# A change to a kernel

A Trainium2 kernel in Tile. Each change is traced through the code before it is run; then its result is given, and at the end why.

## The inputs

From the reference program:

~~~python
D_MODEL = 1024
BATCH = 1
SEQ = 512
DEPTH = 1
ML_HEADS = 4
ML_HEAD_DIM = 128
ML_WIDTH = ML_HEADS * ML_HEAD_DIM
ML_CHUNK = 128
CONV_WIDTH = 4
ATT_Q_HEADS = 8
ATT_KV_HEADS = 2
ATT_HEAD_DIM = 64
ATT_WIDTH = ATT_Q_HEADS * ATT_HEAD_DIM
ATT_KV_WIDTH = ATT_KV_HEADS * ATT_HEAD_DIM
WINDOW = 128
ROPE_THETA = 10000.0
D_MIX = ML_WIDTH + ATT_WIDTH
COL_SIZES = (2 * ML_WIDTH, ML_WIDTH, ML_WIDTH, ML_HEADS, ML_HEADS, ATT_WIDTH, ATT_KV_WIDTH, ATT_KV_WIDTH)
SPLIT_POINTS = tuple(sum(COL_SIZES[:i + 1]) for i in range(len(COL_SIZES) - 1))
D_IN_PROJ = sum(COL_SIZES)
N_GROUPS = 4
EXPERTS_PER_GROUP = 8
N_EXPERTS = N_GROUPS * EXPERTS_PER_GROUP
TOP_K_INNER = 2
D_EXPERT = 256
LN_EPS = 1e-5
ALPHA = (2.0 * DEPTH) ** 0.25
BETA = (8.0 * DEPTH) ** -0.25
kernel_name = "hymba_mlstm_swa_hiermoe_deepnorm"
~~~

The reference program's inputs, by name, type and shape:

~~~text
x: float32 [1, 512, 1024]
w_in: float32 [1, 1024, 2824]
conv_w: float32 [1, 4, 1024]
conv_b: float32 [1, 1024]
mlstm_gate_bias: float32 [1, 2, 4]
mlstm_norm_w: float32 [1, 512]
attn_sinks: float32 [1, 8]
w_out: float32 [1, 1024, 1024]
ln1_w: float32 [1, 1024]
ln1_b: float32 [1, 1024]
w_group_router: float32 [1, 1024, 4]
b_group_router: float32 [1, 4]
w_expert_router: float32 [1, 1024, 32]
b_expert_router: float32 [1, 32]
w_exp_gate: float32 [1, 32, 1024, 256]
w_exp_up: float32 [1, 32, 1024, 256]
w_exp_down: float32 [1, 32, 256, 1024]
ln2_w: float32 [1, 1024]
ln2_b: float32 [1, 1024]
~~~

## The kernel

This version passes the check below. Parts that the changes do not touch are left out, as marked.

~~~python
from itertools import chain
import numpy as np
import concourse.bass as bass
import concourse.tile as tile
from concourse import mybir
from concourse._compat import with_exitstack
from concourse.masks import make_identity
F32 = mybir.dt.float32
F32R = mybir.dt.float32r
BF16 = mybir.dt.bfloat16
F16 = mybir.dt.float16
I32 = mybir.dt.int32
U32 = mybir.dt.uint32
AF = mybir.ActivationFunctionType
OP = mybir.AluOpType
AX = mybir.AxisListType
ENG = mybir.EngineType
T = 512
DM = 1024
NCH = 4
P = 128
DIN = 2824
NE = 32
DE = 256
CAP = 64
NBLK = 48
ALPHA = 2.0 ** 0.25
EPS = 1e-5
BIG = 200000.0
SLOT = 1056
N0, NM, NR, NX = 12, 18, 10, 0
XPAIRS = 1
NV = 2
def ap_of(src, offset, dims):
    return bass.AP(tensor=src.tensor, offset=src.offset + offset, ap=dims)
@with_exitstack
def layer_kernel(ctx, tc, x, w_in, conv_w, conv_b, gate_bias, norm_w, sinks, w_out, ln1_w, ln1_b,
                 w_gr, b_gr, w_er, b_er, w_gate, w_up, w_down, ln2_w, ln2_b, cos_t, sin_t, out,
                 dbg=None):
    nc = tc.nc
    V, A, G, TE, SP = nc.vector, nc.scalar, nc.gpsimd, nc.tensor, nc.sync
    C = ctx.enter_context(tc.tile_pool(name="consts", bufs=1))
    W = ctx.enter_context(tc.tile_pool(name="small", bufs=2))
    PS = ctx.enter_context(tc.tile_pool(name="psum", bufs=1, space=bass.MemoryType.PSUM))
    DR = ctx.enter_context(tc.tile_pool(name="dram", bufs=1, space=bass.MemoryType.DRAM))
    ctx.enter_context(tc.manual_schedule(engines={ENG.SP}))
    pools = {}
    def open_pool(key, n, size, side):
        cm = tc.tile_pool(name=key, bufs=n, side=side, reuse_waits="tile")
        pools[key] = (cm, cm.__enter__(), size)
    def close_pool(key):
        pools.pop(key)[0].__exit__(None, None, None)
    def slot(name, dt=F32, pool="mix"):
        _, p_, n = pools[pool]
        return p_.tile([P, n], dt, tag="s", name=name)
    free = []
    def open_ring(key, n, side):
        open_pool(key, n, DM, side)
        free.extend([key] * n)
    def rslot(name):
        key = free.pop(0)
        return slot(name, pool=key)[:, :DM], key
    open_ring("ring0", N0, "left")
    open_pool("mix", NM, SLOT, "left")
    open_pool("wr", NR, SLOT, "left")
    open_pool("xt", 8, DM, "right")
    def bank(name, n=512, tag="m"):
        return PS.tile([P, n], F32, tag=tag, name=name, bufs={"m": 4, "t": 2, "pj": 2}[tag])
    def show(name, ap):
        if dbg is not None and name in dbg:
            SP.dma_start(dbg[name], ap)
    x2 = x.rearrange("b s d -> (b s) d")
    o2 = out.rearrange("b s d -> (b s) d")
    win = w_in[0]
    yd = DR.tile([2 * T, DM], F32, name="yd")
    COLS = [(2048, 264), (2312, 256), (2568, 256)] + [(256 * i, 256) for i in range(8)]
    raws = {}
    def load_w(i):
        c0, n = COLS[i]
        r = []
        for h in range(2):
            t = slot("wraw", pool="wr")[:, :4 * n].rearrange("p (j n) -> p j n", j=4)
            SP.dma_start(t, ap_of(win, h * 512 * DIN + c0, [[DIN, P], [P * DIN, 4], [1, n]]))
            r.append(t)
        raws[i] = r
    xc = []
    for c in range(NCH):
        t = slot("xc")[:, :DM]
        SP.dma_start(t, x2[c * P:(c + 1) * P])
        xc.append(t)
        if c == 0:
            load_w(0)
    ident = C.tile([P, P], F32, name="ident")
    make_identity(nc, ident)
    def bload(t, src, n):
        G.dma_start(t, ap_of(src, 0, [[0, P], [1, n]]))
        return t
    gbias = bload(C.tile([P, 8], F32, name="gbias"), gate_bias, 8)
    def par(*steps):
        steps = list(steps)
        while steps:
            for g in list(steps):
                if next(g, True):
                    steps.remove(g)
    def split(hi, lo, src, eng=V):
        A.activation(hi, src, AF.Copy)
        eng.tensor_tensor(lo, src, hi, op=OP.subtract)
    def mm3(o, lh, ll, rh, rl, start, stop):
        TE.matmul(o, lh, rh, start=start, stop=False)
        TE.matmul(o, ll, rh, start=False, stop=False)
        TE.matmul(o, lh, rl, start=False, stop=stop)
    def rsqrt(o, v, n):
        G.tensor_scalar(o, v, EPS, None, op0=OP.add)
        G.tensor_tensor(o, o, mhalf[:, 0:n], op=OP.pow)
    def ln_apply(xin, st, w, b, xo):
        mv = W.tile([P, 2], F32, name="lnmv")
        V.bn_aggr(mv, st)
        rs = W.tile([P, 1], F32, name="lnrs")
        rsqrt(rs, mv[:, 1:2], 1)
        for h in range(2):
            hs = slice(h * 512, (h + 1) * 512)
            V.scalar_tensor_tensor(xin[:, hs], xin[:, hs], mv[:, 0:1], w[:, hs], op0=OP.subtract,
                                   op1=OP.mult)
            V.scalar_tensor_tensor(xo[:, hs], xin[:, hs], rs, b[:, hs], op0=OP.mult, op1=OP.add)
    xh = [slot("xh", F32R, "xt").rearrange("p (j n) -> p j n", j=2) for _ in range(4)]
    xl = [slot("xl", F32R, "xt").rearrange("p (j n) -> p j n", j=2) for _ in range(4)]
    def x_t(c):
        for g in range(2):
            p_ = bank("xt", tag="t").rearrange("p (j n) -> p j n", j=4)
            for j in range(4):
                k = g * 4 + j
                TE.transpose(p_[:, j], xc[c][:, k * P:(k + 1) * P], ident)
            for h in range(2):
                q = g * 2 + h
                split(xh[q][:, :, c * P:(c + 1) * P], xl[q][:, :, c * P:(c + 1) * P],
                      p_[:, 2 * h:2 * h + 2])
    ws = {}
    def split_w(i):
        raw = raws.pop(i)
        n = COLS[i][1]
        r = []
        for h in range(2):
            hi = slot("wh", F32R, "wr")[:, :4 * n].rearrange("p (j n) -> p j n", j=4)
            lo = slot("wl", F32R, "wr")[:, :4 * n].rearrange("p (j n) -> p j n", j=4)
            split(hi, lo, raw[h])
            r.append((hi, lo))
        ws[i] = r
    def xs_mm(o, i, c):
        for j in range(8):
            hi, lo = ws[i][j // 4]
            cs = slice(c * P, (c + 1) * P)
            mm3(o, xh[j // 2][:, j % 2, cs], xl[j // 2][:, j % 2, cs], hi[:, j % 4], lo[:, j % 4],
                j == 0, j == 7)
    tq = {}
# ... lines 155 to 157 left out
    gates = C.tile([P, NCH, 8], F32, name="gates")
    def unit_att(i, c):
# ... lines 160 to 167 left out
        elif i == 1:
            A.copy(tq[c][:, off:off + n], p_[:, :n])
        else:
            A.copy(tq[c][:, off:648], p_[:, :648 - off])
            A.copy(av[:, c], p_[:, 648 - off:n])
    qk = [slot("qk")[:, :DM].rearrange("p (j n) -> p j n", j=2) for _ in range(4)]
    def qk_of(m):
        return qk[m // 2][:, m % 2]
    def unit_qk(m):
        i, half = 3 + m // 2, m % 2
# ... lines 178 to 191 left out
        V.scalar_tensor_tensor(qk_of(m), th, 1.0, acc, op0=OP.add, op1=OP.mult)
# ... lines 193 to 196 left out
    def unit_v(i, h):
        hf = i - 7
        p_ = bank("pj", tag="pj").rearrange("p (c n) -> p c n", c=2)
        for a in range(2):
            xs_mm(p_[:, a], i, 2 * h + a)
        A.copy(va[h][:, :, 2 * hf:2 * hf + 2, 0:128], p_.rearrange("p c (h d) -> p c h d", h=2))
    def unit_o(i, h):
        hf = i - 9
        hs = slice(hf * 256, (hf + 1) * 256)
        p_ = bank("pj", tag="pj").rearrange("p (c n) -> p c n", c=2)
        for a in range(2):
            xs_mm(p_[:, a], i, 2 * h + a)
        A.activation(og[h][:, :, hs], p_, AF.Tanh, scale=0.5)
        V.scalar_tensor_tensor(og[h][:, :, hs], og[h][:, :, hs], 1.0,
                               nw[:, None, hs].to_broadcast([P, 2, 256]), op0=OP.add, op1=OP.mult)
# ... lines 212 to 222 left out
        cs = cosd[:, c].rearrange("p (t d) -> p t d", t=2)
# ... lines 224 to 236 left out
    def att_t(c):
        s = rq[c]
        p_ = bank("qt", tag="t").rearrange("p (j n) -> p j n", j=4)
        for j in range(4):
            TE.transpose(p_[:, j], s[:, j * P:(j + 1) * P], ident)
        A.copy(attT[c // 2][:, c % 2], p_)
        p2 = bank("kt", tag="t").rearrange("p (j n) -> p j n", j=4)
        for v in range(2):
            TE.transpose(p2[:, v], s[:, 512 + v * P:512 + (v + 1) * P], ident)
        A.copy(kT[:, :, c * P:(c + 1) * P], p2[:, 0:2])
    def att_s(c, v):
        if v == 0:
            pr[c] = slot("pr")[:, :DM].rearrange("p (h n) -> p h n", h=8)
            den[c] = W.tile([P, 5, 8], F32, name="den")
# ... lines 251 to 282 left out
    def att_p(c, v):
        p_ = bank("pt", tag="t").rearrange("p (h n) -> p h n", h=4)
        for h in range(4):
            TE.transpose(p_[:, h], pr[c][:, 4 * v + h], ident)
        t = slot("pT")[:, :DM].rearrange("p (t h n) -> p t h n", t=2, h=4)
        pT[c, v] = t
        V.tensor_mul(t[:, 1], p_, triu[:, None].to_broadcast([P, 4, P]))
        if c:
            V.tensor_mul(t[:, 0], p_, kprev[:, None].to_broadcast([P, 4, P]))
    def att_o(c):
        p_ = bank("av")
        for t in ((0, 1) if c else (1,)):
            for v in range(2):
                TE.matmul(p_[64 * v:64 * v + 64], av[:, c - 1 + t, 64 * v:64 * v + 64],
                          pT[c, v][:, t].rearrange("p h n -> p (h n)"),
                          start=(t == 0 or c == 0), stop=(t == 1))
        A.copy(attT[c // 2][:, c % 2], p_.rearrange("p (g n) -> p g n", g=4))
# ... lines 300 to 305 left out
    mcol = C.tile([P, 4], F32, name="mcol")
    tok = C.tile([P, 4, NCH, 4], F32, name="tok")
    dec = C.tile([P, NCH, 4], F32, name="dec")
    V.memset(mcol, 0.0)
    def gates_lf():
        f = gates[:, :, 4:8]
        u = W.tile([P, NCH, 4], F32, name="glf")
        V.scalar_tensor_tensor(u, f, -1.0, f, op0=OP.mult, op1=OP.min)
        A.activation(u, u, AF.Exp)
        A.activation(u, u, AF.Ln, bias=1.0)
        V.scalar_tensor_tensor(lfp[:, :, 0:4], f, 0.0, u, op0=OP.min, op1=OP.subtract)
        V.tensor_copy(ip[:, :, 0:4], gates[:, :, 0:4])
    def gates_rows():
        l2 = lfp.rearrange("p c h -> p (c h)")
        p_ = bank("gr", tag="t")
        TE.matmul(p_[:, 0:P], l2, triu, start=True, stop=True)
        TE.matmul(p_[:, P:2 * P], ip.rearrange("p c h -> p (c h)"), ident, start=True, stop=False)
        TE.matmul(p_[:, P:2 * P], l2, ntriu, start=False, stop=True)
        ab, ta = row[0], row[1]
        V.tensor_copy(ab, p_[:, 0:P])
        V.tensor_copy(ta, p_[:, P:2 * P])
        cm = row[2]
        V.tensor_tensor_scan(cm, ta, ta, -3e38, op0=OP.max, op1=OP.max)
        for c in range(NCH - 1):
            r = slice(32 * c, 32 * c + 4)
            V.scalar_tensor_tensor(mcol[32 * c + 32:32 * c + 36, 0:1], cm[r, P - 1:P], mcol[r, 0:1],
                                   ab[r, P - 1:P], op0=OP.max, op1=OP.add)
        V.tensor_scalar(cm, cm, mcol[:, 0:1], None, op0=OP.max)
        V.tensor_scalar(mcol[:, 1:2], cm[:, P - 1:P], -1.0, None, op0=OP.mult)
        V.tensor_tensor(ab, ab, cm, op=OP.add)
        A.activation(row[3], cm, AF.Exp, bias=mcol[:, 0:1], scale=-1.0)
        A.activation(row[4], ab, AF.Exp, scale=-1.0)
        A.activation(row[5], ta, AF.Exp, bias=mcol[:, 1:2])
        A.activation(mcol[:, 2:3], mcol[:, 0:1], AF.Exp, bias=mcol[:, 1:2])
        V.tensor_scalar(cm, cm, -1.0, None, op0=OP.mult)
    def gates_tok():
        p_ = bank("gt", tag="t").rearrange("p (q n) -> p q n", q=4)
        for q, r in enumerate((1, 3, 4, 5)):
            TE.transpose(p_[:, q], row[r], ident)
        V.tensor_copy(tok, p_.rearrange("p q (c h) -> p q c h", c=NCH)[:, :, :, 0:4])
        V.tensor_scalar(tok[:, 3], tok[:, 3], 0.25 * 128.0 ** -0.5, None, op0=OP.mult)
        p2 = bank("gd", tag="t")
        TE.matmul(p2[:, 0:P], mcol[:, 2:3].to_broadcast([P, P]), ident, start=True, stop=True)
        V.tensor_copy(dec, p2[:, 0:P].rearrange("p (c h) -> p c h", c=NCH)[:, :, 0:4])
    st = {}
    hml = {}
    def ml_w(c):
        p_ = bank("mw").rearrange("p (h n) -> p h n", h=4)
        TE.matmul(p_, identb, negm[:, None].to_broadcast([P, 4, P]), start=True, stop=False)
        for h in range(4):
            r = 32 * c + h
            TE.matmul(p_[:, h], ident[:, r:r + 1].to_broadcast([P, P]), row[2], start=False, stop=h == 3)
        st[c] = slot("st")[:, :DM].rearrange("p (t h n) -> p t h n", t=2, h=4)
        for h in range(4):
            A.activation(st[c][:, 0, h], p_[:, h], AF.Exp, bias=tok[:, 0, c, h:h + 1])
    def ml_s(c):
        p_ = bank("ms").rearrange("p (h n) -> p h n", h=4)
        cs = slice(c * P, (c + 1) * P)
        for h in range(4):
            TE.matmul(p_[:, h], qk_of(4 + h)[:, cs], qk_of(h)[:, cs], start=True, stop=True)
        V.scalar_tensor_tensor(st[c][:, 0], p_, 0.25 * 128.0 ** -0.5, st[c][:, 0], op0=OP.mult,
                               op1=OP.mult)
        if c < NCH - 1:
            p2 = bank("mk", tag="t").rearrange("p (h n) -> p h n", h=4)
            for h in range(4):
                TE.transpose(p2[:, h], qk_of(4 + h)[:, cs], ident)
            for h in range(4):
                A.activation(st[c][:, 1, h], p2[:, h], AF.Copy, scale=tok[:, 3, c, h:h + 1])
    def ml_n(c):
        cs = slice(c * P, (c + 1) * P)
        vc = va[c // 2][:, c % 2]
        if c % 2 == 0:
# ... lines 378 to 380 left out
        sm = W.tile([P, 4, 4], F32, name="mls")
        for g in range(2):
            pi = bank("ni")[:, 0:258].rearrange("p (h d) -> p h d", h=2)
            for a in range(2):
                h = 2 * g + a
                TE.matmul(pi[:, a], st[c][:, 0, h], vc[:, h], start=True, stop=True)
            if c:
                pc = bank("nc")[:, 0:258].rearrange("p (h d) -> p h d", h=2)
                for a in range(2):
                    h = 2 * g + a
                    TE.matmul(pc[:, a], qk_of(h)[:, cs], cst[:, h], start=True, stop=True)
                for a in range(2):
                    h = 2 * g + a
                    A.activation(num[:, h], pc[:, a], AF.Copy, scale=tok[:, 1, c, h:h + 1])
                V.tensor_add(num[:, 2 * g:2 * g + 2], num[:, 2 * g:2 * g + 2], pi)
            else:
                A.copy(num[:, 2 * g:2 * g + 2], pi)
        V.scalar_tensor_tensor(sm[:, 0], num[:, :, 128], -1.0, num[:, :, 128], op0=OP.mult, op1=OP.max)
        V.tensor_max(sm[:, 0], sm[:, 0], tok[:, 2, c])
        V.reciprocal(sm[:, 0], sm[:, 0])
        V.tensor_mul(hc, num[:, :, 0:128], sm[:, 0, :, None].to_broadcast([P, 4, P]))
        bs = W.tile([P, 4, 6], F32, name="mlb")
        mv = W.tile([P, 4, 2], F32, name="mlmv")
        for h in range(4):
            V.bn_stats(bs[:, h], hc[:, h])
            V.bn_aggr(mv[:, h], bs[:, h])
        rsqrt(sm[:, 1], mv[:, :, 1], 4)
        for h in range(4):
            V.tensor_scalar(hc[:, h], hc[:, h], mv[:, h, 0:1], sm[:, 1, h:h + 1], op0=OP.subtract,
                            op1=OP.mult)
    def ml_g(c):
        hc = hml[c // 2][:, c % 2].rearrange("p h d -> p (h d)")
        V.tensor_mul(hc, hc, og[c // 2][:, c % 2])
    def ml_c(c):
        vc = va[c // 2][:, c % 2]
        for g in range(2):
            pu = bank("nu")[:, 0:258].rearrange("p (h d) -> p h d", h=2)
            for a in range(2):
                h = 2 * g + a
                TE.matmul(pu[:, a], st[c][:, 1, h], vc[:, h], start=True, stop=True)
            for a in range(2):
                h = 2 * g + a
                if c:
                    V.scalar_tensor_tensor(cst[:, h], cst[:, h], dec[:, c, h:h + 1], pu[:, a],
                                           op0=OP.mult, op1=OP.add)
                else:
                    V.tensor_copy(cst[:, h], pu[:, a])
    def load_part(e, i):
        src = (w_gate, w_up, w_down)[i // 2][0]
        a = src[e] if isinstance(e, int) else src[bass.ds(e, 1)].rearrange("o k n -> (o k) n")
        t, key = rslot("we")
        keys.append(key)
        if i >= 4:
            SP.dma_start(t, a.rearrange("(p j) n -> p j n", p=P)[:, i - 4])
        else:
            t = t.rearrange("p (j n) -> p j n", j=4)
            SP.dma_start(t, a.rearrange("(p j) n -> p j n", p=P)[:, 4 * (i % 2):4 * (i % 2) + 4])
        return t
    keys = []
    def release(p, down):
        free.extend(keys[12 * p + 8:12 * p + 12] if down else keys[12 * p:12 * p + 8])
    loads = [(p, i, b) for p in range(16) for i in range(6) for b in range(2)]
    pairs = {p: ([], []) for p in range(16)}
    def prefetch(n):
        while loads and n > 0:
            p, i, b = loads.pop(0)
            pairs[p][b].append(load_part(2 * p + b, i))
            n -= 1
    def load_pair(es):
        r = ([], [])
        for i in range(6):
            for b in range(2):
                r[b].append(load_part(es[b], i))
        return r
    def need(i):
        if i not in raws:
            load_w(i)
        split_w(i)
    with tc.manual_schedule(engines={ENG.PE, ENG.DVE, ENG.Activation}):
        x_t(0)
        need(0)
        x_t(1)
        for c in range(NCH):
            unit_att(0, c)
            if c < 2:
                x_t(c + 2)
    identb = C.tile([P, P], BF16, name="identb")
    G.tensor_copy(identb, ident)
    onesb = C.tile([P, P], BF16, name="onesb")
    G.memset(onesb, 1.0)
    def tri(name, mult, op, dt=F32, val=1.0, fill=0.0):
        t = C.tile([P, P], F32, name=name) if dt == F32 else W.tile([P, P], F32, name="trif", bufs=1)
        G.memset(t, val)
        G.affine_select(t, t, pattern=[[mult, P]], compare_op=op, fill=fill, base=0,
                        channel_multiplier=-mult)
        if dt == F32:
            return t
        u = C.tile([P, P], dt, name=name)
        G.tensor_copy(u, t)
        return u
    sink = bload(C.tile([P, 8], F32, name="sink"), sinks, 8)
    csn = slot("csn")
# ... lines 483 to 486 left out
    cw = C.tile([P, 4, 8], F32, name="cw")
    for j in range(4):
        G.dma_start(cw[:, j], ap_of(conv_w, j * DM, [[1, P], [P, 8]]))
    cb = C.tile([P, 8], F32, name="cb")
    G.dma_start(cb, ap_of(conv_b, 0, [[1, P], [P, 8]]))
    triu = tri("triu", 1, OP.is_ge)
    ktri = tri("ktri", -1, OP.is_ge, I32)
    negm = tri("negm", 1, OP.is_ge, BF16, val=0.0, fill=-1e30)
    stril = tri("stril", 1, OP.is_gt, BF16)
    ntriu = C.tile([P, P], F32, name="ntriu")
    G.tensor_scalar(ntriu, triu, -1.0, None, op0=OP.mult)
    kprev = C.tile([P, P], F32, name="kprev")
    G.tensor_scalar(kprev, triu, -1.0, 1.0, op0=OP.mult, op1=OP.add)
    nw = bload(csn[:, 512:1024], norm_w, 512)
    G.tensor_scalar(nw, nw, 0.5, None, op0=OP.mult)
    rw = C.tile([P, 8, 36], F32, name="rw")
    G.dma_start(rw[:, :, 0:4], ap_of(w_gr, 0, [[4, P], [4 * P, 8], [1, 4]]))
    G.dma_start(rw[:, :, 4:36], ap_of(w_er, 0, [[32, P], [32 * P, 8], [1, 32]]))
    rb = C.tile([P, 36], F32, name="rb")
    G.dma_start(rb[:, 0:4], ap_of(b_gr, 0, [[0, P], [1, 4]]))
    G.dma_start(rb[:, 4:36], ap_of(b_er, 0, [[0, P], [1, 32]]))
    mhalf = C.tile([P, 4], F32, name="mhalf")
    G.memset(mhalf, -0.5)
    iot = C.tile([P, 2 * P], F32, name="iot")
    G.iota(iot, pattern=[[1, 2 * P]], base=0, channel_multiplier=0, allow_small_or_imprecise_dtypes=True)
    iot64 = C.tile([P, 7], F32, name="iot64")
    G.iota(iot64, pattern=[[64, 7]], base=64, channel_multiplier=0, allow_small_or_imprecise_dtypes=True)
    destc = C.tile([P, NCH, 2], F32, name="destc")
    G.iota(destc, pattern=[[P, NCH], [T, 2]], base=1, channel_multiplier=1,
           allow_small_or_imprecise_dtypes=True)
    for i in (1, 2):
        need(i)
# ... lines 519 to 542 left out
    units += [(i, unit_o, (i, h)) for i in (9, 10) for h in range(2)]
    for u, (i, f, a) in enumerate(units):
        if i not in ws:
            need(i)
# ... lines 547 to 553 left out
    def load_wo(kt):
        t = slot("wo", pool="wr")[:, :DM]
        if kt < 4:
            SP.dma_start(t, wo[kt * P:(kt + 1) * P])
        else:
            for v in range(2):
                SP.dma_start(t[64 * v:64 * v + 64], ap_of(wo, (512 + v * 256 + (kt - 4) * 64) * DM,
                                                          [[DM, 64], [1, DM]]))
        pool = "wr" if kt >= 4 else "wo"
        hi = slot("woh", F32R, pool)[:, :DM]
        lo = slot("wol", F32R, pool)[:, :DM]
        split(hi, lo, t, V if kt >= 4 else G)
        wos[kt] = (hi, lo)
    x1, x1h, x1l, amh, mlm, pys = [], [], [], {}, {}, {}
    def pair_of(d, c, name):
        if c // 2 not in d:
            d[c // 2] = [slot(name, F32R)[:, :DM].rearrange("p (c k n) -> p c k n", c=2, k=4)
                         for _ in range(2)]
        return [t[:, c % 2] for t in d[c // 2]]
    def att_split(c):
        hi, lo = pair_of(amh, c, "ams")
        split(hi, lo, attT[c // 2][:, c % 2])
    def ml_split(c):
        p_ = bank("mt", tag="t").rearrange("p (h n) -> p h n", h=4)
        for h in range(4):
            TE.transpose(p_[:, h], hml[c // 2][:, c % 2, h], ident)
        hi, lo = pair_of(mlm, c, "mls")
        split(hi, lo, p_)
    def out_mm(c, att, halves=(0, 1)):
        hi, lo = pair_of(amh if att else mlm, c, "")
        if att:
            pys[c] = [bank("py", tag="pj" if c == 2 else "m") for _ in range(2)]
        for h in halves:
            hs = slice(h * 512, (h + 1) * 512)
            for k in range(4):
                wh, wl = wos[4 * att + k]
                mm3(pys[c][h], hi[:, k], lo[:, k], wh[:, hs], wl[:, hs], bool(att) and k == 0,
                    not att and k == 3)
    def vec(name, src, t=None):
        t = slot(name)[:, :DM] if t is None else t
        SP.dma_start(t, ap_of(src, 0, [[0, P], [1, DM]]))
        return t
    ohs = C.tile([P, NCH, NE], BF16, name="ohs")
    rsc = slot("rsc")
    oh = rsc[:, 768:1024].rearrange("p (c k e) -> p c k e", c=NCH, k=2)
    rank = C.tile([P, NCH, 2], F32, name="rank")
    idf = C.tile([P, NCH, 2], F32, name="idf")
    cola = C.tile([P, NCH, 2], F32, name="cola")
    cwt = C.tile([P, NCH, 2], F32, name="cwt")
    gl8s = [C.tile([P, 8], F32, name=f"gl8{i}") for i in range(NCH)]
# ... lines 604 to 606 left out
    def norm_a(c, halves=(0, 1)):
        xc_ = x1[c]
        if c not in n1:
            n1[c] = (W.tile([P, 2, 6], F32, name="lnst"), W.tile([P, 4], F32, name="lnmv"))
        s6, mv = n1[c]
        for h in halves:
            hs = slice(h * 512, (h + 1) * 512)
            V.scalar_tensor_tensor(xc_[:, hs], xc_[:, hs], ALPHA, pys[c][h], op0=OP.mult, op1=OP.add)
            V.bn_stats(s6[:, h], xc_[:, hs])
        if 1 in halves:
            V.bn_aggr(mv[:, 0:2], s6)
            rsqrt(mv[:, 2:3], mv[:, 1:2], 1)
# ... lines 619 to 637 left out
    def x1_split(c):
        v = x1[c].rearrange("p (q j) -> p j q", j=8)
        x1h.append(slot("x1h", F32R)[:, :DM].rearrange("p (j q) -> p j q", j=8))
        x1l.append(slot("x1l", F32R)[:, :DM].rearrange("p (j q) -> p j q", j=8))
        split(x1h[c], x1l[c], v, G)
    xts = {}
    def route_t(c):
        xt = slot("x1T")[:, :DM].rearrange("p (j n) -> p j n", j=8)
        xts[c] = xt
        for g in range(2):
            p_ = bank("rt", tag="t").rearrange("p (j n) -> p j n", j=4)
            for j in range(4):
                k = 4 * g + j
                TE.transpose(p_[:, j], x1[c][:, k * P:(k + 1) * P], ident)
            A.copy(xt[:, 4 * g:4 * g + 4], p_)
    pls = {}
    def route_m(c):
        pls[c] = bank("lg")
        for j in range(8):
            TE.matmul(pls[c][:, 0:36], xts[c][:, j], rw[:, j], start=j == 0, stop=j == 7)
    rds = {}
    def route_d(c):
        lg = W.tile([P, 36], F32, name="lg", bufs=4)
# ... lines 661 to 665 left out
        gm = W.tile([P, 8], F32, name="gm", bufs=4)
        gi = W.tile([P, 8], U32, name="gi")
# ... lines 668 to 671 left out
        r = W.tile([P, 12], F32, name="rr", bufs=4)
        V.tensor_copy(r[:, 3:4], gi[:, 0:1])
        yield
        og_ = W.tile([P, 4], F32, name="ohg")
# ... lines 676 to 680 left out
        ev = W.tile([P, 8], F32, name="ev", bufs=4)
        ix = W.tile([P, 8], U32, name="ix")
# ... lines 683 to 687 left out
        yield
        V.tensor_tensor(oh[:, c], iot[:, None, 0:NE].to_broadcast([P, 2, NE]),
                        idf[:, c, :, None].to_broadcast([P, 2, NE]), op=OP.is_equal)
        yield
        V.tensor_add(ohs[:, c], oh[:, c, 0], oh[:, c, 1])
        yield
        rds[c] = (r, gm, ev)
    def route_w(c):
# ... lines 696 to 698 left out
        ex = W.tile([P, 4], F32, name="rex")
# ... lines 700 to 704 left out
        yield
        V.tensor_scalar(r[:, 9:10], r[:, 8:9], 1.0, None, op0=OP.add)
        yield
        V.reciprocal(r[:, 9:10], r[:, 9:10])
# ... lines 709 to 715 left out
    def route_r(c):
        pk = bank("rk")
        TE.matmul(pk[:, 0:NE], stril, ohs[:, c], start=True, stop=c == 0)
        for b in range(c):
            TE.matmul(pk[:, 0:NE], onesb, ohs[:, b], start=False, stop=b == c - 1)
        t2 = W.tile([P, 2, NE], F32, name="rkt")
        V.tensor_mul(t2, oh[:, c], pk[:, None, 0:NE].to_broadcast([P, 2, NE]))
        yield
        V.tensor_reduce(rank[:, c], t2, axis=AX.X, op=OP.add)
        yield
        V.scalar_tensor_tensor(cola[:, c], idf[:, c], float(CAP), rank[:, c], op0=OP.mult, op1=OP.add)
        yield
        u = W.tile([P, 2], F32, name="over")
# ... lines 729 to 731 left out
        yield
    def hot_tiles():
        return (slot("oh")[:, :DM].rearrange("p (c s) -> p c s", c=NCH),
                slot("ohr", F32R)[:, :DM].rearrange("p (c s) -> p c s", c=NCH))
    def hot(ts, c, col):
        V.tensor_scalar(ts[0][:, c], iot, col[:, 0:1], None, op0=OP.is_equal)
        yield
        V.scalar_tensor_tensor(ts[1][:, c], iot, col[:, 1:2], ts[0][:, c], op0=OP.is_equal, op1=OP.add)
        yield
    def pick(p_, j2, o, c, g, n=2):
        for s, w in enumerate((x1h, x1l)):
            TE.matmul(p_[:, j2, 0:P * n], w[c][:, 2 * g + j2], o[:, c, 0:P * n], start=c == 0 and s == 0 and j2 == 0,
                      stop=c == NCH - 1 and s == 1 and j2 == 1)
    def pick_out(xs, p_, g, n=2):
        d = xs[g // 2][:, 2 * (g % 2):2 * (g % 2) + 2, 0:P * n]
        if g % 2:
            V.tensor_copy(d, p_[:, :, 0:P * n])
        else:
            A.copy(d, p_[:, :, 0:P * n])
    def xs_tiles():
        return [slot("xs")[:, :DM].rearrange("p (j n) -> p j n", j=4) for _ in range(2)]
    def hots(p):
        ts, steps = hots_of(p)
        par(steps)
        return ts[1]
    def hots_of(p):
        ts = hot_tiles()
        def steps():
            t = W.tile([P, 8], F32, name="pcol")
            V.tensor_scalar(t, cola.rearrange("p c k -> p (c k)") if p < 16 else q[:, 6], -float(P * p),
                            None, op0=OP.add)
            yield
            for c in range(NCH):
                yield from hot(ts, c, t[:, 2 * c:2 * c + 2])
        return ts, steps()
    def pairs_x(o, n):
        xs = xs_tiles()
        for g in range(4):
            p_ = bank("xp", tag="t").rearrange("p (j n) -> p j n", j=2)
            for j in range(2):
                for c in range(NCH):
                    pick(p_, j, o, c, g, n)
            pick_out(xs, p_, g, n)
        return xs
    oh0 = None
    def first_hot(c):
        nonlocal oh0
        if c == 0:
            oh0 = hot_tiles()
        return hot(oh0, c, cola[:, c])
    xp0 = []
    def first_pick(c):
        if c == 0:
            xp0.extend(bank("xp", tag=t).rearrange("p (j n) -> p j n", j=2) for t in ("pj", "pj", "m", "m"))
        for g in range(4):
            for j in range(2):
                pick(xp0[g], j, oh0[1], c, g)
    NP = 16 + XPAIRS
    def pair_gu(xs, b, wa, wb):
        pg = bank("pg")
        for u in range(2):
            for j in range(8):
                for ab, w in enumerate((wa, wb)):
                    TE.matmul(pg[64 * ab:64 * ab + 64, 256 * u:256 * u + 256],
                              xs[j // 4][:, j % 4, P * b + 64 * ab:P * b + 64 * ab + 64], w[2 * u + j // 4][:, j % 4],
                              start=j == 0, stop=j == 7)
        return pg
    def pair_h(pg):
        h = slot("hid")[:, 0:DE]
        A.activation(h, pg[:, 0:256], AF.Silu)
        V.tensor_mul(h, h, pg[:, 256:512])
        return h
    def dn_mm(h, wa, wb):
        ph = bank("ph", tag="t")[:, 0:256].rearrange("p (j n) -> p j n", j=2)
        hv = h.rearrange("p (q j) -> p j q", j=2)
        for j in range(2):
            TE.transpose(ph[:, j], hv[:, j], ident)
        ht = slot("ht")[:, 0:256].rearrange("p (j n) -> p j n", j=2)
        V.tensor_copy(ht, ph)
        py = [bank("yo"), bank("yo")]
        for u in range(2):
            for j in range(2):
                for ab, w in enumerate((wa, wb)):
                    TE.matmul(py[u][64 * ab:64 * ab + 64], ht[:, j, 64 * ab:64 * ab + 64],
                              w[4 + j][:, 512 * u:512 * u + 512], start=j == 0, stop=j == 1)
        return py
    def put(ys, si):
        G.indirect_dma_start(out=yd[:, :], out_offset=bass.IndirectOffsetOnAxis(ap=si, axis=0),
                             in_=ys, in_offset=None, bounds_check=2 * T - 1, oob_is_err=False)
    def pair_dn(h, wa, wb, si, cs):
        py = dn_mm(h, wa, wb)
        ys = slot("ys")[:, :DM]
        A.activation(ys[:, 0:512], py[0], AF.Copy, scale=cs)
        V.tensor_scalar(ys[:, 512:1024], py[1], cs, None, op0=OP.mult)
        put(ys, si)
    q = C.tile([P, 7, 8], F32, name="slq")
    rk8 = rank.rearrange("p c k -> p (c k)")
    id8 = idf.rearrange("p c k -> p (c k)")
    idxs = C.tile([P, NBLK // 2], I32, name="idxs")
    eid = C.tile([1, 16], I32, name="eid")
    nxp = C.tile([1, 1], I32, name="nxp")
    xcn = C.tile([NE, 10], F32, name="xcn")
    xi = C.tile([P, NE], F32, name="xi")
    xb = C.tile([P, NE], F32, name="xb")
    tv = C.tile([P, 2, NBLK // 2], F32, name="tv")
    cws = C.tile([P, NBLK // 2], F32, name="cws")
    tabs = []
    def slots_a():
        pn = bank("cnt")
        for c in range(NCH):
            TE.matmul(pn[0:NE, 0:1], ohs[:, c], onesb[:, 0:1], start=c == 0, stop=c == NCH - 1)
        V.tensor_copy(xcn[:, 8:9], pn[0:NE, 0:1])
        yield
        V.tensor_scalar(xcn[:, 0:7], iot64[0:NE], xcn[:, 8:9], None, op0=OP.is_lt)
        yield
        V.tensor_reduce(xcn[:, 9:10], xcn[:, 0:7], axis=AX.X, op=OP.add)
        yield
    def slots_b():
        ohr = slot("ohrk")[:, 0:512].rearrange("p (a e) -> p a e", a=8)
        ohb = slot("ohbk")[:, 0:768].rearrange("p (a t e) -> p a t e", a=8, t=2)
        c8 = cwt.rearrange("p c k -> p (c k)")
        tabs.extend((ohr, ohb))
        px = bank("xcum")
        xcb = xcn[:, 9:10].to_broadcast([NE, P])
        TE.matmul(px[:, 0:NE], xcb, triu[0:NE, 0:NE], start=True, stop=True)
        V.tensor_copy(xi, px[:, 0:NE])
        yield
        TE.matmul(px[:, 64:64 + NE], xcb, ident[0:NE, 0:NE], start=True, stop=True)
        V.tensor_sub(xb, xi, px[:, 64:64 + NE])
        yield
        o8 = oh.rearrange("p c k e -> p (c k) e")
        tmp = rsc[:, 0:256].rearrange("p (a e) -> p a e", a=8)
        V.tensor_mul(tmp, o8, xb[:, None].to_broadcast([P, 8, NE]))
        yield
        V.tensor_reduce(q[:, 0], tmp, axis=AX.X, op=OP.add)
        yield
        V.tensor_tensor(tmp[:, :, 0:7], rk8[:, :, None].to_broadcast([P, 8, 7]),
                        iot64[:, None].to_broadcast([P, 8, 7]), op=OP.is_ge)
        yield
        V.tensor_reduce(q[:, 1], tmp[:, :, 0:7], axis=AX.X, op=OP.add)
        yield
        V.scalar_tensor_tensor(q[:, 2], q[:, 1], -64.0, rk8, op0=OP.mult, op1=OP.add)
        yield
        V.scalar_tensor_tensor(q[:, 3], q[:, 1], 31.0, q[:, 0], op0=OP.add, op1=OP.add)
        yield
        V.tensor_sub(q[:, 3], q[:, 3], id8)
# ... lines 878 to 883 left out
        yield
        V.scalar_tensor_tensor(q[:, 6], q[:, 3], float(CAP), q[:, 2], op0=OP.mult, op1=OP.add)
        yield
        V.tensor_tensor(ohr, iot[:, None, 0:CAP].to_broadcast([P, 8, CAP]),
# ... lines 888 to 890 left out
        for i in range(8):
            for t, w in enumerate((d8, c8)):
                V.tensor_scalar(ohb[:, i, t], iot[:, 0:NBLK], q[:, 3, i:i + 1], w[:, i:i + 1],
                                op0=OP.is_equal, op1=OP.mult)
                yield
    def slots_c():
# ... lines 897 to 902 left out
        for h in range(2):
            V.tensor_copy(tv[64 * h:64 * h + 64, 0], pv[:, 0, h])
            V.tensor_copy(cws[64 * h:64 * h + 64], pv[:, 1, h])
        V.tensor_scalar(tv[:, 1], tv[:, 0], 0.0, BIG, op0=OP.is_equal, op1=OP.mult)
        V.scalar_tensor_tensor(tv[:, 1], tv[:, 0], -1.0, tv[:, 1], op0=OP.add, op1=OP.add)
        V.tensor_copy(idxs, tv[:, 1])
        ecm = rsc[0:1, 256:768].rearrange("p (a e) -> p a e", a=16)
        V.tensor_tensor(ecm, xi[0:1, None].to_broadcast([1, 16, NE]),
                        iot[0:1, 0:16, None].to_broadcast([1, 16, NE]), op=OP.is_le)
        ef = C.tile([1, 20], F32, name="ef")
        V.tensor_reduce(ef[:, 0:16], ecm, axis=AX.X, op=OP.add)
        V.tensor_scalar(eid, ef[:, 0:16], float(NE - 1), None, op0=OP.min)
        V.tensor_scalar(ef[:, 16:17], xi[0:1, NE - 1:NE], 0.5, 0.25, op0=OP.mult, op1=OP.add)
        V.tensor_copy(nxp, ef[:, 16:17])
    close_pool("xt")
    open_pool("wo", 8, DM, "right")
# ... lines 919 to 925 left out
    for c in range(NCH):
        x1.append(slot("x1")[:, :DM])
        G.tensor_copy(x1[c][:, 0:1], attT[1][:, 1, 0, 0:1])
        SP.dma_start(x1[c], x2[c * P:(c + 1) * P])
    l1w, l1b = vec("l1w", ln1_w), vec("l1b", ln1_b)
    free.extend(["mix"] * NX)
# ... lines 932 to 941 left out
    norm_a(0)
    par(norm_b(0))
    out_mm(1, 0)
    ml_split(3)
    out_mm(3, 1)
    norm_a(1)
    par(norm_b(1))
    close_pool("wr")
    open_ring("ring1", NR, "left")
    prefetch(NR)
    xs = xs_tiles()
    with tc.manual_schedule(engines={ENG.PE, ENG.DVE, ENG.Pool}):
        route_t(0)
        out_mm(2, 0)
        route_m(0)
        x1_split(0)
        norm_a(2)
        par(norm_b(2), route_d(0))
        route_t(1)
        out_mm(3, 0, (0,))
        x1_split(1)
        route_m(1)
        norm_a(3, (0,))
        par(route_d(1), chain(route_r(0), first_hot(0)))
        out_mm(3, 0, (1,))
        norm_a(3, (1,))
        route_t(2)
        route_m(2)
        par(norm_b(3))
        x1_split(2)
        first_pick(0)
        route_t(3)
        par(route_d(2), chain(route_r(1), first_hot(1)))
        route_m(3)
        x1_split(3)
        par(route_r(2))
        par(route_d(3), first_hot(2))
        first_pick(1)
        first_pick(2)
        par(route_r(3))
        par(first_hot(3))
        first_pick(3)
        for g in range(4):
            pick_out(xs, xp0[g], g)
        par(slots_a())
        pg = pair_gu(xs, 0, *pairs[0])
        hn, steps = hots_of(2)
        hn = hn[1]
        par(slots_b(), *[route_w(c) for c in range(NCH)], steps)
        hs01 = [pair_h(pg)]
        hs01.append(pair_h(pair_gu(xs, 1, *pairs[1])))
        slots_c()
    close_pool("wo")
    open_ring("ring2", 8, "right")
    prefetch(8)
    for n, t in (("idxs", idxs), ("eid", eid), ("cwt", cwt), ("idf", idf), ("rank", rank)):
        show(n, t)
    zt = slot("zt")[:, :DM]
    G.memset(zt, 0.0)
    put(zt, idxs[:, 16:17])
    tok16 = C.tile([P, 4], F32, name="tok16")
    V.tensor_scalar(tok16[:, 0:1], tv[:, 0, 16:17], T + 0.5, -float(T), op0=OP.is_gt, op1=OP.mult)
    V.scalar_tensor_tensor(tok16[:, 0:1], tv[:, 0, 16:17], -1.0, tok16[:, 0:1], op0=OP.add, op1=OP.add)
    V.tensor_scalar(tok16[:, 1:2], tok16[:, 0:1], -2.0 * P, None, op0=OP.add)
    nx = nc.values_load(nxp[0:1, 0:1], min_val=0, max_val=8)
    prev = None
    for p in range(16):
        release(p, False)
        if p:
            release(p - 1, True)
        if p + 2 < 16:
            while loads and free:
                prefetch(1)
        elif p == 14:
            pairs[16] = load_pair([SP.value_load(eid[0:1, k:k + 1], min_val=0, max_val=NE - 1)
                                   for k in range(2)])
        wa, wb = pairs.pop(p)
        h = hs01[p] if p < 2 else pair_h(pair_gu(xs, p % 2, wa, wb))
        if p % 2:
            xs = pairs_x(hn, min(2, NP - p - 1))
            if p + 3 < NP:
                hn = hots(p + 3)
        if prev:
            pair_dn(*prev)
        prev = (h, wa, wb, idxs[:, p:p + 1], cws[:, p:p + 1])
    pair_dn(*prev)
    release(15, False)
    release(15, True)
    def dyn_hot():
        ts = hot_tiles()
        for c in range(NCH):
            par(hot(ts, c, dcol[:, 2 * c:2 * c + 2]))
        return ts[1]
    def dyn_pair(it):
        ig = W.tile([P, 1], I32, name="dig")
        V.tensor_copy(ig, idxs[:, bass.ds(it + 16, 1)])
        cs = W.tile([P, 1], F32, name="dcs")
        V.tensor_copy(cs, cws[:, bass.ds(it + 16, 1)])
        V.tensor_scalar(dcol, dcol, -float(P), None, op0=OP.add)
        ws2 = load_pair([SP.value_load(eid[0:1, bass.ds(it * 2 + i, 1)], min_val=0, max_val=NE - 1)
                         for i in range(2)])
        pair_dn(pair_h(pair_gu(pairs_x(dyn_hot(), 1), 0, *ws2)), *ws2, ig, cs)
    dcol = C.tile([P, 8], F32, name="dcol")
    V.tensor_scalar(dcol, q[:, 6], -float(P * (NP - 1)), None, op0=OP.add)
    with tc.For_i(XPAIRS, nx, 1) as it:
        dyn_pair(it)
    release(17, False)
    release(17, True)
    ya = [[rslot("ya")[0] for _ in range(2)] for _ in range(NCH)]
    for c in range(NCH):
        for k in range(2):
            SP.dma_start(ya[c][k], yd[k * T + c * P:k * T + (c + 1) * P])
        if c == 0:
            l2w, l2b = vec("l2w", ln2_w, rslot("l2w")[0]), vec("l2b", ln2_b, rslot("l2b")[0])
    wa, wb = pairs.pop(16)
    py = dn_mm(pair_h(pair_gu(xs, 0, wa, wb)), wa, wb)
    oh2 = slot("oh2", F32R)[:, 0:T]
    for i in range(2):
        V.tensor_scalar(oh2[:, 256 * i:256 * i + 256], iot, tok16[:, i:i + 1], None, op0=OP.is_equal)
    yh, yl = slot("yh", F32R)[:, :DM], slot("yl", F32R)[:, :DM]
    for u in range(2):
        us = slice(512 * u, 512 * u + 512)
        A.activation(yh[:, us], py[u], AF.Copy, scale=cws[:, 16:17])
        V.scalar_tensor_tensor(yl[:, us], py[u], cws[:, 16:17], yh[:, us], op0=OP.mult, op1=OP.subtract)
    xa = []
    for c in range(NCH):
        z = slot("xa")[:, :DM]
        xa.append(z)
        v = z.rearrange("p (q j) -> p j q", j=8)
        G.tensor_add(v, x1h[c].bitcast(F32), x1l[c].bitcast(F32))
        for h in range(2):
            hs = slice(h * 512, (h + 1) * 512)
            p_ = bank("zc")
            for s, t in enumerate((yh, yl)):
                TE.matmul(p_, oh2[:, c * P:(c + 1) * P], t[:, hs], start=s == 0, stop=s == 1)
            V.scalar_tensor_tensor(z[:, hs], z[:, hs], ALPHA, p_, op0=OP.mult, op1=OP.add)
    for c in range(NCH):
        z = xa[c]
        s6 = W.tile([P, 2, 6], F32, name="lnst")
        for k in range(2):
            for h in range(2):
                hs = slice(h * 512, (h + 1) * 512)
                V.tensor_add(z[:, hs], z[:, hs], ya[c][k][:, hs])
                if k:
                    V.bn_stats(s6[:, h], z[:, hs])
        mv = W.tile([P, 4], F32, name="lnmv")
        V.bn_aggr(mv[:, 0:2], s6)
        rsqrt(mv[:, 2:3], mv[:, 1:2], 1)
        V.tensor_scalar(mv[:, 3:4], mv[:, 2:3], mv[:, 0:1], -1.0, op0=OP.mult, op1=OP.mult)
        for h in range(2):
# ... lines 1092 to 1094 left out
            G.tensor_add(z[:, hs], z[:, hs], l2b[:, hs])
        SP.dma_start(o2[c * P:(c + 1) * P], z)
    close_pool("ring2")
    close_pool("ring1")
    close_pool("mix")
    close_pool("ring0")
_INS = ["x", "w_in", "conv_w", "conv_b", "mlstm_gate_bias", "mlstm_norm_w", "attn_sinks", "w_out",
        "ln1_w", "ln1_b", "w_group_router", "b_group_router", "w_expert_router", "b_expert_router",
        "w_exp_gate", "w_exp_up", "w_exp_down", "ln2_w", "ln2_b"]
def rope_tables():
    half = 32
    inv = (np.float32(10000.0) ** (-np.arange(half, dtype=np.float32) / np.float32(half))).astype(np.float32)
    ang = np.arange(T, dtype=np.float32)[:, None] * inv[None, :]
    c, s = np.cos(ang).astype(np.float32), np.sin(ang).astype(np.float32)
    return (np.ascontiguousarray(np.concatenate([c, c], 1)),
            np.ascontiguousarray(np.concatenate([-s, s], 1)))
def kernel(**inputs):
    import concourse.bacc as bacc
    from concourse.bass_utils import run_bass_kernel_spmd
    nc = bacc.Bacc("TRN2", target_bir_lowering=False, num_devices=1)
    arrays, args = {}, []
    named = [(n, np.ascontiguousarray(inputs[n])) for n in _INS]
    named += list(zip(("rope_cos", "rope_sin"), rope_tables()))
    for name, a in named:
        arrays[f"in_{name}"] = a
        args.append(nc.dram_tensor(f"in_{name}", a.shape, mybir.dt.from_np(a.dtype),
                                   kind="ExternalInput").ap())
    args.append(nc.dram_tensor("out_0", (1, T, DM), F32, kind="ExternalOutput").ap())
    with tile.TileContext(nc) as tc:
        layer_kernel(tc, *args)
    r = run_bass_kernel_spmd(nc, [arrays], core_ids=[0])
    return r.results[0]["out_0"]
~~~

## The check

Each version is built for the chip and then run in the instruction-level simulator with its race detector on. The run must end, and the outputs must be finite and agree with the reference within bounds. A version can fail by a data race, a semaphore race, a deadlock, NaN or inf, wrong values, a read of memory that it has not written, or a refusal by the build. The simulator fills memory that was never written with NaN and refuses most reads of bytes that still belong to an earlier tile. Tile gives a tile its slot at its first write; tiles of one tag take their slots in the order in which the code first writes them, while other ready work may be reordered; a deadlock over slots is found when the kernel is built.

## Change 1, to the kernel above

~~~diff
--- before.py
+++ after.py
@@ -31,6 +31,7 @@
 N0, NM, NR, NX = 12, 18, 10, 0
 XPAIRS = 1
 NV = 2
+LP = 2
 def ap_of(src, offset, dims):
     return bass.AP(tensor=src.tensor, offset=src.offset + offset, ap=dims)
 @with_exitstack
@@ -425,16 +426,17 @@
                                            op0=OP.mult, op1=OP.add)
                 else:
                     V.tensor_copy(cst[:, h], pu[:, a])
-    def load_part(e, i):
+    def part(e, i):
         src = (w_gate, w_up, w_down)[i // 2][0]
         a = src[e] if isinstance(e, int) else src[bass.ds(e, 1)].rearrange("o k n -> (o k) n")
+        a = a.rearrange("(p j) n -> p j n", p=P)
+        return a[:, i - 4] if i >= 4 else a[:, 4 * (i % 2):4 * (i % 2) + 4]
+    def load_part(e, i):
         t, key = rslot("we")
         keys.append(key)
-        if i >= 4:
-            SP.dma_start(t, a.rearrange("(p j) n -> p j n", p=P)[:, i - 4])
-        else:
+        if i < 4:
             t = t.rearrange("p (j n) -> p j n", j=4)
-            SP.dma_start(t, a.rearrange("(p j) n -> p j n", p=P)[:, 4 * (i % 2):4 * (i % 2) + 4])
+        SP.dma_start(t, part(e, i))
         return t
     keys = []
     def release(p, down):
@@ -796,34 +798,38 @@
                               xs[j // 4][:, j % 4, P * b + 64 * ab:P * b + 64 * ab + 64], w[2 * u + j // 4][:, j % 4],
                               start=j == 0, stop=j == 7)
         return pg
-    def pair_h(pg):
-        h = slot("hid")[:, 0:DE]
+    def pair_h(pg, h=None):
+        h = slot("hid")[:, 0:DE] if h is None else h
         A.activation(h, pg[:, 0:256], AF.Silu)
         V.tensor_mul(h, h, pg[:, 256:512])
         return h
-    def dn_mm(h, wa, wb):
+    def dn_mm(h, wt, ht=None):
         ph = bank("ph", tag="t")[:, 0:256].rearrange("p (j n) -> p j n", j=2)
         hv = h.rearrange("p (q j) -> p j q", j=2)
         for j in range(2):
             TE.transpose(ph[:, j], hv[:, j], ident)
-        ht = slot("ht")[:, 0:256].rearrange("p (j n) -> p j n", j=2)
+        ht = (slot("ht")[:, 0:256] if ht is None else ht).rearrange("p (j n) -> p j n", j=2)
         V.tensor_copy(ht, ph)
         py = [bank("yo"), bank("yo")]
-        for u in range(2):
-            for j in range(2):
-                for ab, w in enumerate((wa, wb)):
+        for j in range(2):
+            for ab in range(2):
+                w = wt(ab, 4 + j)
+                for u in range(2):
                     TE.matmul(py[u][64 * ab:64 * ab + 64], ht[:, j, 64 * ab:64 * ab + 64],
-                              w[4 + j][:, 512 * u:512 * u + 512], start=j == 0, stop=j == 1)
+                              w[:, 512 * u:512 * u + 512], start=j == 0, stop=j == 1)
         return py
     def put(ys, si):
         G.indirect_dma_start(out=yd[:, :], out_offset=bass.IndirectOffsetOnAxis(ap=si, axis=0),
                              in_=ys, in_offset=None, bounds_check=2 * T - 1, oob_is_err=False)
-    def pair_dn(h, wa, wb, si, cs):
-        py = dn_mm(h, wa, wb)
-        ys = slot("ys")[:, :DM]
+    def finish(py, si, cs, ys=None):
+        ys = slot("ys")[:, :DM] if ys is None else ys
         A.activation(ys[:, 0:512], py[0], AF.Copy, scale=cs)
         V.tensor_scalar(ys[:, 512:1024], py[1], cs, None, op0=OP.mult)
         put(ys, si)
+    def held(*w):
+        return lambda ab, i: w[ab][i]
+    def pair_dn(h, wa, wb, si, cs):
+        finish(dn_mm(h, held(wa, wb)), si, cs)
     q = C.tile([P, 7, 8], F32, name="slq")
     rk8 = rank.rearrange("p c k -> p (c k)")
     id8 = idf.rearrange("p c k -> p (c k)")
@@ -1003,7 +1009,41 @@
     V.tensor_scalar(tok16[:, 0:1], tv[:, 0, 16:17], T + 0.5, -float(T), op0=OP.is_gt, op1=OP.mult)
     V.scalar_tensor_tensor(tok16[:, 0:1], tv[:, 0, 16:17], -1.0, tok16[:, 0:1], op0=OP.add, op1=OP.add)
     V.tensor_scalar(tok16[:, 1:2], tok16[:, 0:1], -2.0 * P, None, op0=OP.add)
-    nx = nc.values_load(nxp[0:1, 0:1], min_val=0, max_val=8)
+    def dyn_pair(it):
+        ig = W.tile([P, 1], I32, name="dig")
+        V.tensor_copy(ig, idxs[:, bass.ds(it + 16, 1)])
+        cs = W.tile([P, 1], F32, name="dcs")
+        V.tensor_copy(cs, cws[:, bass.ds(it + 16, 1)])
+        V.tensor_scalar(dcol, dcol, -float(P), None, op0=OP.add)
+        es = [SP.value_load(eid[0:1, bass.ds(it * 2 + i, 1)], min_val=0, max_val=NE - 1)
+              for i in range(2)]
+        ts = hot_tiles()
+        for c in range(NCH):
+            par(hot(ts, c, dcol[:, 2 * c:2 * c + 2]))
+        xd = pairs_x(ts[1], 1)
+        wd = [ts[0].rearrange("p c s -> p (c s)"), slot("wd")[:, :DM]]
+        def dload(ab, i):
+            w = wd[ab]
+            SP.dma_start(w.rearrange("p (j n) -> p j n", j=4) if i < 4 else w, part(es[ab], i))
+            return w
+        pg = bank("pg")
+        for u in range(2):
+            for g in range(2):
+                for ab in range(2):
+                    w = dload(ab, 2 * u + g).rearrange("p (j n) -> p j n", j=4)
+                    for j in range(4):
+                        TE.matmul(pg[64 * ab:64 * ab + 64, 256 * u:256 * u + 256],
+                                  xd[g][:, j, 64 * ab:64 * ab + 64], w[:, j], start=g + j == 0,
+                                  stop=g + j == 4)
+        t = slot("hdyn")
+        h = pair_h(pg, t[:, 0:DE])
+        finish(dn_mm(h, dload, t[:, DE:2 * DE]), ig, cs, xd[0].rearrange("p j n -> p (j n)"))
+    dcol = C.tile([P, 8], F32, name="dcol")
+    def dyn_loop():
+        V.tensor_scalar(dcol, q[:, 6], -float(P * (NP - 1)), None, op0=OP.add)
+        nx = nc.values_load(nxp[0:1, 0:1], min_val=0, max_val=8)
+        with tc.For_i(XPAIRS, nx, 1) as it:
+            dyn_pair(it)
     prev = None
     for p in range(16):
         release(p, False)
@@ -1024,29 +1064,11 @@
         if prev:
             pair_dn(*prev)
         prev = (h, wa, wb, idxs[:, p:p + 1], cws[:, p:p + 1])
+        if p == LP:
+            dyn_loop()
     pair_dn(*prev)
     release(15, False)
     release(15, True)
-    def dyn_hot():
-        ts = hot_tiles()
-        for c in range(NCH):
-            par(hot(ts, c, dcol[:, 2 * c:2 * c + 2]))
-        return ts[1]
-    def dyn_pair(it):
-        ig = W.tile([P, 1], I32, name="dig")
-        V.tensor_copy(ig, idxs[:, bass.ds(it + 16, 1)])
-        cs = W.tile([P, 1], F32, name="dcs")
-        V.tensor_copy(cs, cws[:, bass.ds(it + 16, 1)])
-        V.tensor_scalar(dcol, dcol, -float(P), None, op0=OP.add)
-        ws2 = load_pair([SP.value_load(eid[0:1, bass.ds(it * 2 + i, 1)], min_val=0, max_val=NE - 1)
-                         for i in range(2)])
-        pair_dn(pair_h(pair_gu(pairs_x(dyn_hot(), 1), 0, *ws2)), *ws2, ig, cs)
-    dcol = C.tile([P, 8], F32, name="dcol")
-    V.tensor_scalar(dcol, q[:, 6], -float(P * (NP - 1)), None, op0=OP.add)
-    with tc.For_i(XPAIRS, nx, 1) as it:
-        dyn_pair(it)
-    release(17, False)
-    release(17, True)
     ya = [[rslot("ya")[0] for _ in range(2)] for _ in range(NCH)]
     for c in range(NCH):
         for k in range(2):
@@ -1054,7 +1076,7 @@
         if c == 0:
             l2w, l2b = vec("l2w", ln2_w, rslot("l2w")[0]), vec("l2b", ln2_b, rslot("l2b")[0])
     wa, wb = pairs.pop(16)
-    py = dn_mm(pair_h(pair_gu(xs, 0, wa, wb)), wa, wb)
+    py = dn_mm(pair_h(pair_gu(xs, 0, wa, wb)), held(wa, wb))
     oh2 = slot("oh2", F32R)[:, 0:T]
     for i in range(2):
         V.tensor_scalar(oh2[:, 256 * i:256 * i + 256], iot, tok16[:, i:i + 1], None, op0=OP.is_equal)
~~~

### Trace

1. The diff, hunk by hunk.
- `LP = 2`: new constant.
- `part` is split from `load_part`; DRAM slices of the expert weights.
- `pair_h` and `dn_mm` take optional tiles; `dn_mm` loops j, ab, u over two "m" banks; new `finish` and `held`.
- New `dyn_pair`: "mix" tiles oh, ohr, two xs, wd, hdyn; banks "t" and "m"; SP weight loads into `wd[ab]`. `dyn_loop` holds the `dcol` write, `nx` and `For_i`.
- `dyn_loop()` is called at p == 2; the old loop and `release(17, ...)` go.
- The final `dn_mm` uses `held`.

2. `part`. w_gate[e] is [1024, 256], viewed [128, 8, 256]; the slice is [128, 4, 256] and matches `t` with j=4. w_down[e] is [256, 1024], viewed [128, 2, 1024]; `a[:, i - 4]` is [128, 1024]. These equal the old slices.

3. Does the new `dn_mm` order break an accumulation? Order: j=0 gives (ab0,u0), (ab0,u1), (ab1,u0), (ab1,u1), all with start; j=1 repeats them without start. u selects the bank, ab selects partitions 0-63 or 64-127. The Trainium skill, "PSUM — Partial Sum Buffer", states that a first matmul clears the bits of its bank only on the quadrants it writes. Each (bank, quadrant pair) holds one group, so none clears another.

4. `pg` in `dyn_pair`. For u=0: g=0, j=0 starts for each ab; g=1, j=0..3 give g+j = 1..4, so start stays false and stop falls on j=3. For g=0 the sum reaches only 3. For u=1 the start clears the bits of the bank after the u=0 groups have ended; data in columns 0-255 stays. `xd[g][:, j]` meets part `2u+g`, row j, matching `w[2*u + j//4][:, j%4]`. Eight terms per group.

5. Buffer reuse in the body. `ts[0]` is [128, 4, 256] fp32, 1024 elements. `hot` reads `ts[0][:, c]` to make `ts[1]`; `dload(0, 0)` then overwrites all of it. Each `wd[ab]` is loaded six times, each load traced before its matmuls and after the readers of the previous load. In `dn_mm`, `w = wt(ab, 4 + j)` is called once per (j, ab), and both u matmuls follow before the next load. All accesses go through pool tiles, so Tile orders them. DMA source and destination are both fp32 on SP, so no cast arises.
`xd[0]` is written only in columns 0-127 of each j (n=1) and read in `64*ab:64*ab+64`, within that range. As `ys` it is fully written by the two halves in `finish` before `put` reads it. `t[:, 0:256]` is `h` and `t[:, 256:512]` is `ht`: disjoint, both written before being read.

6. Moved reads. `q[:, 6]` is written in `slots_b`, `nxp`, `eid`, `idxs` and `cws` in `slots_c`; both run before the p loop. `dcol` is defined before `dyn_loop` runs. It starts at `q[:,6] - 128*16` and loses 128 per trip, so trip it=1 addresses pair 17 as before. With it ≤ 7, `it + 16` ≤ 23 < 24 columns and `it*2 + 1` ≤ 15 < 16. The writes of `idxs` columns depend on left-out lines of `slots_c`, which the diff leaves alone. The scatter to `yd` now runs earlier but still precedes the `ya` loads.

7. Ring bookkeeping. `free` starts with 12 ring0, 10 ring1 and 8 ring2 keys: 30 loads before the p loop, provided the left-out lines prefetch ring0. p=0 frees 8 (loads reach 38), p=1 frees 8+4 (50), p=2 frees 12 (62). A load issued at p=2 reuses keys[24:32] and keys[20:24], whose readers `pair_gu` for pair 2 and `pair_dn(*prev)` for pair 1 are traced in iteration 2, before `dyn_loop()`. No pre-loop load waits on a post-loop reader. At the end the old code popped 12 keys for the dynamic pair and released them. The new code does neither. At p=14 `free` gains 12 and pair 16 takes 12 of the 26 then free (2 left after p=13's final 10 loads plus 12 gives 14; the figure 26 is corrected to 14), leaving 2. p=15 adds 12 and the tail adds 12: 26. The `ya`, `l2w` and `l2b` tiles need 10. `keys` indices up to 16 are unchanged.

8. PSUM across the loop. At the end of p=2, `pg` of pair 2 has been read by `pair_h`, and `py` of pair 1 by `finish`. No bank is live. The body needs "t" two at a time and "m" three (pg, yo, yo) of 4.

9. Do the "mix" slots suffice? NM = 18. Tiles written before the loop and read after it:
- x1h and x1l: 8, read by `pick` and by `xa`.
- rsc: last read in `slots_c`, so it is dead by the printed lines.
- xs from p=1 (`pairs_x(hn, 2)`): 2, read by `pair_gu` at p=3.
- `hn = hots(4)` from p=1: ohr is read at p=3, 1 tile; its oh tile is dead.
- `h` of pair 2 in `prev`: 1, read at p=3.
- x1, l1w, l1b, ohrk, ohbk, zt, ys: last read before the loop.

Total 12, leaving 6. The body allocates oh, ohr, xs, xs, wd, hdyn: exactly 6. The `ht` and `ys` slots are avoided by the passed tiles, since `ht is None` and `ys is None` are both false. If one further tile stayed live, ohr is dead after `pairs_x`, and the peak would be oh, xs, xs, wd, hdyn = 5 or oh, ohr, xs, xs = 4. All six fit even with no release inside the body. In the old position 10 tiles were live (8 plus xs) and the body took oh, ohr, xs, xs, hid, ht, ys = 7. Left-out lines could hold a mix tile longer; none printed shows such a reader after the loop.

10. Loads in flight across the loop. Ring loads for pairs 3-5 are issued before the loop and read after it. The old code had the same shape for `pairs[16]`, and the ordering rests on Tile's tracked write-to-read edge on each "we" tile. The W tiles dig, dcs and pcol have 2 slots each, and the pcol of `hots(4)` is dead after p=1. `nx` now lives only around the loop, and the p=14 `value_load` registers come after it. The removed block carried no explicit waits. SP is under `manual_schedule`; its order is prefetches of p=2, loop, prefetches of p=3, and step 7 shows the first group needs nothing later.

11. Weighing. The accumulation groups are intact, every moved read has an earlier writer, and the ring has no cycle across the loop. The tightest point is the mix pool: 12 live plus 6 new equals 18, which would show as a build-time deadlock if a left-out line kept more tiles live. The riskiest new access is the repeated SP load into `ts[0]` and into `wd`, closed by `dload` being traced directly before its own matmuls, and the slot count is closed by passing `t[:, DE:2 * DE]` and `xd[0]`. The forecast is a pass, with a slot deadlock as the main remaining risk.

Verdict before the run: it passes the check (chance of passing: 72 in 100).

### Result

The version passed the check.

## Why change 1 passed

A near version deadlocked:

~~~text
DeadlockException: Deadlock detected!
Tile pcol_4116 (needed by I-4117, InstTensorScalarPtr from kernel.py::763) is waiting for a slot of tag 'pcol' (without tag= or offset=, a tile's tag is its name) of pool 'small' (bufs=2); all of that tag's slots are held by pcol_3620, pcol_3868.
Tile oh_3319 (needed by I-3284, BassTileLoopBlock from kernel.py::1044) is waiting for a slot of tag 's' of pool 'mix' (bufs=18); only 12 of that tag's slots are held (by hid_3245, ohr_3156, x1h_2485, x1h_2546, x1h_2638, x1h_2715, x1l_2486, x1l_2547, x1l_2639, x1l_2716, xs_3081, xs_3082), but this control-flow block can't start until as many are free as its body uses.
[cut]
~~~

From that version to this one (the hunks that bear on the fault; one other is left out):

~~~diff
--- before.py
+++ after.py
@@ -799,32 +799,36 @@
                               start=j == 0, stop=j == 7)
         return pg
-    def pair_h(pg):
-        h = slot("hid")[:, 0:DE]
+    def pair_h(pg, h=None):
+        h = slot("hid")[:, 0:DE] if h is None else h
         A.activation(h, pg[:, 0:256], AF.Silu)
         V.tensor_mul(h, h, pg[:, 256:512])
         return h
-    def dn_mm(h, wa, wb):
+    def dn_mm(h, wt, ht=None):
         ph = bank("ph", tag="t")[:, 0:256].rearrange("p (j n) -> p j n", j=2)
         hv = h.rearrange("p (q j) -> p j q", j=2)
         for j in range(2):
             TE.transpose(ph[:, j], hv[:, j], ident)
-        ht = slot("ht")[:, 0:256].rearrange("p (j n) -> p j n", j=2)
+        ht = (slot("ht")[:, 0:256] if ht is None else ht).rearrange("p (j n) -> p j n", j=2)
         V.tensor_copy(ht, ph)
         py = [bank("yo"), bank("yo")]
-        for u in range(2):
-            for j in range(2):
-                for ab, w in enumerate((wa, wb)):
+        for j in range(2):
+            for ab in range(2):
+                w = wt(ab, 4 + j)
+                for u in range(2):
                     TE.matmul(py[u][64 * ab:64 * ab + 64], ht[:, j, 64 * ab:64 * ab + 64],
-                              w[4 + j][:, 512 * u:512 * u + 512], start=j == 0, stop=j == 1)
+                              w[:, 512 * u:512 * u + 512], start=j == 0, stop=j == 1)
         return py
     def put(ys, si):
         G.indirect_dma_start(out=yd[:, :], out_offset=bass.IndirectOffsetOnAxis(ap=si, axis=0),
                              in_=ys, in_offset=None, bounds_check=2 * T - 1, oob_is_err=False)
-    def pair_dn(h, wa, wb, si, cs):
-        py = dn_mm(h, wa, wb)
-        ys = slot("ys")[:, :DM]
+    def finish(py, si, cs, ys=None):
+        ys = slot("ys")[:, :DM] if ys is None else ys
         A.activation(ys[:, 0:512], py[0], AF.Copy, scale=cs)
         V.tensor_scalar(ys[:, 512:1024], py[1], cs, None, op0=OP.mult)
         put(ys, si)
+    def held(*w):
+        return lambda ab, i: w[ab][i]
+    def pair_dn(h, wa, wb, si, cs):
+        finish(dn_mm(h, held(wa, wb)), si, cs)
     q = C.tile([P, 7, 8], F32, name="slq")
     rk8 = rank.rearrange("p c k -> p (c k)")
@@ -1006,21 +1010,4 @@
     V.scalar_tensor_tensor(tok16[:, 0:1], tv[:, 0, 16:17], -1.0, tok16[:, 0:1], op0=OP.add, op1=OP.add)
     V.tensor_scalar(tok16[:, 1:2], tok16[:, 0:1], -2.0 * P, None, op0=OP.add)
-    def dyn_hot():
-        ts = hot_tiles()
-        for c in range(NCH):
-            par(hot(ts, c, dcol[:, 2 * c:2 * c + 2]))
-        return ts[1]
-    def dyn_gu(xs, es):
-        pg = bank("pg")
-        for u in range(2):
-            for ab in range(2):
-                for g in range(2):
-                    w = slot("wd")[:, :DM].rearrange("p (j n) -> p j n", j=4)
-                    SP.dma_start(w, part(es[ab], 2 * u + g))
-                    for j in range(4):
-                        TE.matmul(pg[64 * ab:64 * ab + 64, 256 * u:256 * u + 256],
-                                  xs[g][:, j, 64 * ab:64 * ab + 64], w[:, j], start=g + j == 0,
-                                  stop=g + j == 4)
-        return pg
     def dyn_pair(it):
         ig = W.tile([P, 1], I32, name="dig")
@@ -1031,11 +1018,25 @@
         es = [SP.value_load(eid[0:1, bass.ds(it * 2 + i, 1)], min_val=0, max_val=NE - 1)
               for i in range(2)]
-        h = pair_h(dyn_gu(pairs_x(dyn_hot(), 1), es))
-        wd = [[None] * 6 for _ in range(2)]
-        for j in range(2):
-            for ab in range(2):
-                wd[ab][4 + j] = slot("wd")[:, :DM]
-                SP.dma_start(wd[ab][4 + j], part(es[ab], 4 + j))
-        pair_dn(h, *wd, ig, cs)
+        ts = hot_tiles()
+        for c in range(NCH):
+            par(hot(ts, c, dcol[:, 2 * c:2 * c + 2]))
+        xd = pairs_x(ts[1], 1)
+        wd = [ts[0].rearrange("p c s -> p (c s)"), slot("wd")[:, :DM]]
+        def dload(ab, i):
+            w = wd[ab]
+            SP.dma_start(w.rearrange("p (j n) -> p j n", j=4) if i < 4 else w, part(es[ab], i))
+            return w
+        pg = bank("pg")
+        for u in range(2):
+            for g in range(2):
+                for ab in range(2):
+                    w = dload(ab, 2 * u + g).rearrange("p (j n) -> p j n", j=4)
+                    for j in range(4):
+                        TE.matmul(pg[64 * ab:64 * ab + 64, 256 * u:256 * u + 256],
+                                  xd[g][:, j, 64 * ab:64 * ab + 64], w[:, j], start=g + j == 0,
+                                  stop=g + j == 4)
+        t = slot("hdyn")
+        h = pair_h(pg, t[:, 0:DE])
+        finish(dn_mm(h, dload, t[:, DE:2 * DE]), ig, cs, xd[0].rearrange("p j n -> p (j n)"))
     dcol = C.tile([P, 8], F32, name="dcol")
     def dyn_loop():
~~~

The tightest place is the "mix" pool, tag "s", `NM = 18`, once `dyn_loop()` runs at `p == LP`. The deciding rule comes from the near version's message: the control-flow block "can't start until as many are free as its body uses". That message lists 12 held tiles at the loop: four x1h, four x1l, two xs, one ohr, one hid. That leaves 6.

The near body allocated oh, ohr, two xs, eight `slot("wd")` in `dyn_gu`, four more for the down weights, then hid, ht and ys: 19 tiles. The message does not print the count it required. The loop never started, and the build reported the deadlock, so no program existed. The `pcol` wait is likely downstream of the stalled loop.

This version allocates exactly 6: oh, ohr, two xs, one wd, hdyn. Three places keep it there. `wd = [ts[0].rearrange(...), slot("wd")[:, :DM]]` reloads two tiles through `dload`. `t = slot("hdyn")` holds both `h` and `ht`. `xd[0]` is passed as `ys`.

The j, ab, u order in `dn_mm` lets one weight tile serve both halves before its reload. Its groups sit in separate banks or quadrants, which the Trainium skill, "PSUM — Partial Sum Buffer", states are independent. A chip run is not shown: not run.

The trace in hindsight. Step 9 decided it: 12 live plus 6 in the body equals 18, and the message names the same 12 tiles. False in step 9: the fallback that one further live tile would still fit, "the peak would be ... 5". By the message the block needs its body's slots free at entry: 6 needed, 5 free. Step 7's "26 then free" was corrected there to 14, which recounts: 30+8+13×12−192 = 2, plus 12. Steps 6, 7 and 9 rested on left-out lines. Step 10 leaned on "The old code had the same shape". The pass settles step 11's doubt about further live tiles.

To carry over. When a `For_i` block is moved into the middle of a pipeline, count per pool tag the tiles live across it, add the tiles its body allocates, and compare the sum with `bufs`; where tiles of the tag stay live across the block, do not count on release inside the body. A body can allocate more tiles than `bufs` when none is live across: this one takes five "t" banks (four `xp`, one `ph`) from 2 slots and passed.
